# A change to a kernel

A Trainium2 kernel in raw Bass. Each change is traced through the code before it is run; then its result is given, and at the end why.

## The inputs

From the reference program:

~~~python
D_MODEL = 1024
BATCH = 1
SEQ = 512
DEPTH = 1
DEC_BATCH = 8
DEC_SEQ = 8
PAST_LEN = 4096
PAGE_SIZE = 128
RET_HEADS = 4
RET_DK = 128
RET_DV = 128
GLA_HEADS = 4
GLA_DK = 64
GLA_DV = 128
GLA_GATE_RANK = 16
GLA_GATE_NORM = 16.0
CHUNK = 64
ROPE_BASE = 10000.0
N_EXPERTS = 64
TOP_K = 8
N_GROUPS = 8
TOPK_GROUPS = 4
EXPERT_FF = 256
SHARED_FF = 256
ROUTED_SCALE = 2.5
MOE_BLOCK = 128
EPS = 1e-6
RET_QK_W = RET_HEADS * RET_DK
RET_V_W = RET_HEADS * RET_DV
GLA_QK_W = GLA_HEADS * GLA_DK
GLA_V_W = GLA_HEADS * GLA_DV
MIX_W = RET_V_W + GLA_V_W
IN_WIDTHS = (RET_QK_W, RET_QK_W, RET_V_W, RET_V_W,
             GLA_QK_W, GLA_QK_W, GLA_V_W, GLA_V_W, GLA_GATE_RANK)
IN_W = sum(IN_WIDTHS)
IN_SPLITS = tuple(int(s) for s in np.cumsum(IN_WIDTHS)[:-1])
kernel_name = "hybrid_retention_gla_moe_step"
_drawn_inputs = setup_inputs
def setup_inputs(seed: int = 0) -> dict:
    key = jax.random.key(seed)
    ks = jax.random.split(key, 32)
    f32 = jnp.float32
    def nrm(k, shape, scale):
        return jax.random.normal(k, shape, f32) * scale
    L = DEPTH
    D = D_MODEL
    return {
        "x_prompt": nrm(ks[0], (BATCH, SEQ, D), 1.0),
        "x_sample": nrm(ks[1], (DEC_BATCH, DEC_SEQ, D), 1.0),
        "state_ret": nrm(ks[2], (L, DEC_BATCH, RET_HEADS, RET_DK, RET_DV), 0.5),
        "state_gla": nrm(ks[3], (L, DEC_BATCH, GLA_HEADS, GLA_DK, GLA_DV), 1.0),
        "c_prompt": nrm(ks[4], (BATCH, D), 1.0),
        "c_sample": nrm(ks[5], (DEC_BATCH, D), 1.0),
        "w_ada": nrm(ks[6], (L, D, 6 * D), 0.2 * D ** -0.5),
        "b_ada": nrm(ks[7], (L, 6 * D), 0.02),
        "norm_pre_mix": 1.0 + nrm(ks[8], (L, D), 0.05),
        "norm_post_mix": 1.0 + nrm(ks[9], (L, D), 0.05),
        "norm_pre_ffn": 1.0 + nrm(ks[10], (L, D), 0.05),
        "norm_post_ffn": 1.0 + nrm(ks[11], (L, D), 0.05),
        "w_in": nrm(ks[12], (L, D, IN_W), D ** -0.5),
        "gla_gate_up": nrm(ks[13], (L, GLA_GATE_RANK, GLA_QK_W), GLA_GATE_RANK ** -0.5),
        "gla_gate_bias": nrm(ks[14], (L, GLA_QK_W), 0.1),
        "ret_norm_w": 1.0 + nrm(ks[15], (L, RET_HEADS, RET_DV), 0.05),
        "ret_norm_b": nrm(ks[16], (L, RET_HEADS, RET_DV), 0.02),
        "gla_norm_w": 1.0 + nrm(ks[17], (L, GLA_HEADS, GLA_DV), 0.05),
        "w_out": nrm(ks[18], (L, MIX_W, D), MIX_W ** -0.5),
        "w_router": nrm(ks[19], (L, D, N_EXPERTS), D ** -0.5),
        "router_bias": nrm(ks[20], (L, N_EXPERTS), 0.01),
        "w_exp_gate": nrm(ks[21], (L, N_EXPERTS, D, EXPERT_FF), D ** -0.5),
        "w_exp_up": nrm(ks[22], (L, N_EXPERTS, D, EXPERT_FF), D ** -0.5),
        "w_exp_down": nrm(ks[23], (L, N_EXPERTS, EXPERT_FF, D), EXPERT_FF ** -0.5),
        "w_sh_gate": nrm(ks[24], (L, D, SHARED_FF), D ** -0.5),
        "w_sh_up": nrm(ks[25], (L, D, SHARED_FF), D ** -0.5),
        "w_sh_down": nrm(ks[26], (L, SHARED_FF, D), SHARED_FF ** -0.5),
    }
def setup_inputs(seed=0):
    import zlib
    import numpy as np
    out = dict(_drawn_inputs(seed))
    spreads = {}
    factors = {'norm_post_mix': 6.328,
     'norm_pre_ffn': 2.808,
     'norm_post_ffn': 8.0,
     'ret_norm_w': 6.888,
     'ret_norm_b': 8.0,
     'gla_norm_w': 5.802}
    for name, (base, spread) in spreads.items():
        noise = np.random.default_rng([zlib.crc32(name.encode()), seed]).standard_normal(out[name].shape)
        drawn = base * np.exp(spread * noise) if base else spread * noise
        out[name] = jnp.asarray(drawn.astype(out[name].dtype))
    for name, factor in factors.items():
        out[name] = (out[name] * factor).astype(out[name].dtype)
    return out
~~~

## The kernel

This version passes the check below. Parts that the changes do not touch are left out, as marked.

~~~python
import concourse.bass as bass
from concourse import mybir
from concourse.alu_op_type import AluOpType as ALU
from contextlib import ExitStack
import numpy as np
F32 = mybir.dt.float32
F32R = mybir.dt.float32r
BF16 = mybir.dt.bfloat16
I32 = mybir.dt.int32
U32 = mybir.dt.uint32
ACT = mybir.ActivationFunctionType
AX = mybir.AxisListType
P = 128
D = 1024
KT = D // P
SEQ, SB, SS = 512, 8, 8
NS = SB * SS
N = SEQ + NS
PT = SEQ // P
NT = PT + 1
ROWS = [P] * PT + [NS]
# ... lines 22 to 32 left out
IN_W = C_GA + RANK
C_GO = C_GQ
E, G, TOPK, TOPG, FF = 64, 8, 8, 4, 256
FK = FF // P
# ... lines 37 to 39 left out
NCOND = 1 + SB
GAMMA = [1.0 - 2.0 ** (-5.0 - h) for h in range(H)]
EMPTY = 8192.0
FAR = 1.0e6
# ... lines 44 to 50 stand in the diff
AHEAD = 5
GATHER_AHEAD = 4
SPLIT = 6
PART = SPLIT // 2
INFO = 6
# ... lines 56 to 73 left out
WORK0 = PROJ0 + NT * IN_W
# ... lines 75 to 77 left out
RING_AT = [WORK0, ST0]
GU_AT = [WORK0, ST0, PROJ0, PROJ0 + NT * D]
W_COLS = (2 * KT * FF, FK * D)
# ... lines 81 to 110 left out
    half = DK // 2
# ... lines 112 to 136 left out
def hybrid_step(nc, x_prompt, x_sample, state_ret, state_gla, c_prompt, c_sample, w_ada, b_ada, norm_pre_mix,
# ... lines 138 to 141 left out
    with ctx:
        def sb(name, shape, dt=F32):
            return ctx.enter_context(nc.sbuf_tensor(name, shape, dt))
        def sem(name):
            return ctx.enter_context(nc.semaphore(name))
        def over_arena(name, at, shape, dt=F32R):
# ... lines 148 to 161 left out
        w_gu = [over_arena(f"w_gu{n}", at, [P, 2, KT, FF], F32) for n, at in enumerate(GU_AT)]
        POS0 = PROJ0 + 10 * D
        pos_tab = over_arena("pos_tab", POS0, [P, MAXC * ECOL * NT], BF16)
        OH0 = POS0 + MAXC * ECOL * NT // 2
        onehot = over_arena("onehot", OH0, [P, 2, NT, T], BF16)
        XT0 = OH0 + NT * T
# ... lines 168 to 171 left out
        def region(at, *dims, rows=P, start=0):
            n = int(np.prod(dims))
            v = arena[start:start + rows, at:at + n]
            if len(dims) == 2:
                return v.rearrange("p (a b) -> p a b", a=dims[0])
            if len(dims) == 3:
                return v.rearrange("p (a b c) -> p a b c", a=dims[0], b=dims[1])
            if len(dims) == 4:
                return v.rearrange("p (a b c d) -> p a b c d", a=dims[0], b=dims[1], c=dims[2])
            return v
        def K(name, rows=P):
            o, n = _consts[name]
            return arena[0:rows, o:o + n]
        ident = K("ident")
        proj = region(PROJ0, NT, IN_W)
        hT = region(HT0, KT, N)
# ... lines 188 to 219 left out
        PR_OFF = [0, 512, 896, 1152]
# ... lines 221 to 241 left out
        shared = region(PROJ0 + 5 * D, NT, D)
        x_raw = region(XT0 + 4 * SPLIT * T, 2, 2, T)
        HB0 = XT0 + 4 * SPLIT * T + 4 * T
        h2_buf = region(HB0, 2, D)
        w_sh = region(MOD0, KT, 2 * FF)
        w_sh_down_buf = region(MOD0 + KT * 2 * FF, FK, D)
        assert HB0 + 2 * D <= WORK0
        w_router_buf = sb("w_router_buf", [P, KT, E])
        r_bias = sb("r_bias", [P, E])
        small_at = [_consts["dret"][0]]
        def small(*dims, rows=P):
            at = small_at[0]
# ... lines 254 to 256 left out
        scores, sel, sel2, zeros = small(NT, E), small(E), small(E), small(E)
# ... lines 258 to 260 left out
        taken, taken_far = small(NT, E), small(NT, E)
        weight = region(_consts["dret_s"][0] + 1008, NT, E)
        weight_left = region(_consts["dret_s"][0] + 1008 + NT * E, NT, E)
        assert 1008 + 2 * NT * E <= _consts["seq_rows"][0] - _consts["dret_s"][0]
        wsum = small(4)
        blocks_e = small(4, rows=E)
        in_reach = small(P, rows=E)
        rowf = small(5, P, rows=1)
        tab = region(_consts["before"][0] + P, 4, P, rows=1).bitcast(I32)
        act_rows = region(MOD0 + 2 * FK * D + 4 * FK * T, 2, FF)
        silu_g = region(MOD0 + 2 * FK * D + 4 * FK * T + 2 * FF, 2, FF)
        w_dn = [region(a + W_COLS[0], FK, D) for a in RING_AT]
        x_rows = region(HB0, 2, D)
# ... lines 274 to 281 stand in the diff
        row_idx = sb("row_idx", [P, U], I32)
        slot_w = sb("slot_w", [P, U])
        ranks_low = [region(GU_AT[t % 3 if t < 3 else t - 3], 4, D) for t in range(NT)]
        ranks_mid = [region(a, 2, D) for a in (ST0 + D, WORK0 + D, WORK0 + W_COLS[0] + W_COLS[1], HT0, WORK0 + W_COLS[0])]
        ranks_high = [region(a, 2, D) for a in (ST0 + W_COLS[0], MOD0, MOD0 + 2 * D, _consts["dret"][0], HB0)]
        ffn_sum = [region(a, D) for a in (HB0 + 2 * D, POS0, _consts["dret_s"][0], WORK0, ST0)]
        assert HB0 + 3 * D <= WORK0 and POS0 + D <= XT0
        sq2 = region(WORK0 + 8 * D, D)
        bcg2 = [region(WORK0 + 9 * D, D), region(HT0 + 3 * D, D)]
        ps = ctx.enter_context(nc.psum_tensor("ps", [P, 8, 512], F32))
        s_const = sem("consts_in")
        s_cond = sem("cond_in")
        s_rows = sem("rows_in")
# ... lines 295 to 368 left out
        s_mt = sem("mix_transposed")
        s_mte = sem("mixT_ready")
        s_wout = sem("w_out_in")
        s_wo = sem("mix_psum")
        s_q1 = sem("mix_square_sum")
        s_r1 = sem("mix_rstd")
        s_x1 = sem("x1_ready")
# ... lines 376 to 378 left out
        s_h2d = [sem("h2_stored0"), sem("h2_stored1")]
        s_h2t = sem("h2_transposed")
        s_h2T = sem("h2T_ready")
        s_lg = sem("logits")
        s_sig = sem("router_scores")
        s_tk = sem("experts_taken")
        s_pos = sem("positions_block_ends_and_table_psum")
        s_blk = sem("block_counts_and_blocks_in_reach")
        s_tab = sem("table_ready")
        s_sgu = sem("shared_gate_up")
        s_ssi = sem("shared_silu")
        s_sm = sem("shared_act")
        s_sht = sem("shared_actT_psum")
        s_shte = sem("shared_actT")
        s_sy = sem("shared_psum")
        s_sye = sem("shared_ready")
        s_wgu = [sem(f"w_gate_up_in{b}") for b in range(U)]
        s_wdn = [sem(f"w_down_in{r}") for r in range(RING)]
# ... lines 397 to 423 left out
        s_yb = [sem(f"rank_rows_in{t}") for t in range(NT)]
        s_add = sem("combined")
        s_q3 = sem("ffn_square_sum")
        s_r3 = sem("ffn_rstd")
# ... lines 428 to 434 stand in the diff
            return a_prompt[0, t * P:(t + 1) * P, :] if t < PT else a_sample.rearrange("b s d -> (b s) d")
        def last_turn(eng):
            return eng.value_load(tab[0:1, 3, 0:1], min_val=-(-MIN_BLOCKS // U) - 1, max_val=-(-MAX_BLOCKS // U) - 1)
        @block.sync
        def _(sp):
# ... lines 440 to 451 left out
            sp.dma_start(mod1_bias.rearrange("p c n -> p (c n)"), b_ada[0:1, 0:2 * D]).then_inc(s_rows, 16)
            sp.dma_start(norm_mix, norm_pre_mix[0:1, :].broadcast_to([P, D])).then_inc(s_rows, 16)
# ... lines 454 to 465 left out
            sp.dma_start(gate_bias[:, :], gla_gate_bias[0:1, :].broadcast_to([P, GK_W])).then_inc(s_small, 16)
            sp.dma_start(w_router_buf[:, :, :], w_router[0].rearrange("(p k) e -> p k e", k=KT)).then_inc(s_small, 16)
            sp.dma_start(r_bias[:, :], router_bias[0:1, :].broadcast_to([P, E])).then_inc(s_small, 16)
# ... lines 469 to 476 left out
            sp.dma_start(mod2_bias.rearrange("p c n -> p (c n)"), b_ada[0:1, 2 * D:6 * D]).then_inc(s_rows, 16)
            for at, w in ((0, norm_post_mix), (2, norm_pre_ffn), (3, norm_post_ffn)):
                sp.dma_start(mod2[:, 2 * at:2 * at + 2].rearrange("p c n -> p (c n)"),
                             w[0:1, :].broadcast_to([NCOND, D])).then_inc(s_rows, 16)
# ... lines 481 to 493 left out
            for n, w in enumerate((ret_norm_w, ret_norm_b, gla_norm_w)):
                sp.dma_start(head_w[:, n], w.rearrange("a h v -> a (h v)").broadcast_to([P, RET_W])).then_inc(s_small, 16)
# ... lines 496 to 511 left out
            sp.dma_start(bc2[:, 0:3].rearrange("p c d -> p (c d)"), mod_rows[0:1, 0:3 * D].broadcast_to([P, 3 * D])).then_inc(s_bc2, 16)
            def load_x_again(t):
                if t >= 2:
                    sp.wait_ge(s_x1, t - 1)
                sp.dma_start(x_buf[0:ROWS[t], t % 2], tok_rows(x_prompt, x_sample, t)).then_inc(s_x[t % 2], 16)
            def store_h2(t):
                sp.wait_ge(s_h2, t + 1)
                sp.dma_start(h2_rows[t * P:t * P + ROWS[t], :], h2_buf[0:ROWS[t], t % 2]).then_inc(s_h2d[t % 2], 16)
            load_x_again(0)
            load_x_again(1)
            for n, w in enumerate((w_sh_gate, w_sh_up)):
                sp.dma_start(w_sh[:, :, n * FF:(n + 1) * FF],
                             w[0].rearrange("(p k) f -> p k f", k=KT)).then_inc(s_rows, 16)
            sp.dma_start(w_sh_down_buf, w_sh_down[0].rearrange("(p k) d -> p k d", k=FK)).then_inc(s_rows, 16)
# ... lines 526 to 535 left out
            for b in range(SB):
                sp.dma_start(bc2[b * SS:(b + 1) * SS, 3:6].rearrange("p c d -> p (c d)"),
                             mod_rows[1 + b:2 + b, 0:3 * D].broadcast_to([SS, 3 * D])).then_inc(s_bc2, 16)
# ... lines 539 to 543 left out
            def load_gate_up(j, b, wait):
                e = sp.value_load(tab[0:1, 2, bass.ds(j, 1)] if not isinstance(j, int) else tab[0:1, 2, j:j + 1],
                                  min_val=0, max_val=E - 1)
                if wait:
                    sp.wait_ge(s_gu, j - U + 1)
                gate = w_exp_gate[0, bass.ds(e, 1)].rearrange("a (p k) f -> (a p) k f", k=KT)
                up = w_exp_up[0, bass.ds(e, 1)].rearrange("a (p k) f -> (a p) k f", k=KT)
                sp.dma_start(w_gu[b][:, 0], gate).then_inc(s_wgu[b], 16)
                sp.dma_start(w_gu[b][:, 1], up).then_inc(s_wgu[b], 16)
            def load_down(j, b, wait):
                e = sp.value_load(tab[0:1, 2, bass.ds(j, 1)] if not isinstance(j, int) else tab[0:1, 2, j:j + 1],
                                  min_val=0, max_val=E - 1)
                if wait:
                    sp.wait_ge(s_dlo, j - RING + 1)
                down = w_exp_down[0, bass.ds(e, 1)].rearrange("a (p k) d -> (a p) k d", k=FK)
# ... lines 559 to 569 stand in the diff
            for rows, buf in kept(N, shared):
                sp.dma_start(rows, buf).then_inc(s_mst, 16)
            sp.wait_ge(s_mst, 32 + 64)
            load_gate_up(3, 3, False)
            sp.dma_start(bcg2[0], mod_rows[0:1, 3 * D:4 * D].broadcast_to([P, D])).then_inc(s_bcg, 16)
            for b in range(SB):
                sp.dma_start(bcg2[1][b * SS:(b + 1) * SS], mod_rows[1 + b:2 + b, 3 * D:4 * D].broadcast_to([SS, D])).then_inc(s_bcg, 16)
# ... lines 577 to 619 left out
            def step(ins):
                steps[0] += 1
                ins.then_inc(s_g, 1)
                g.wait_ge(s_g, steps[0])
# ... lines 624 to 688 left out
        def _(a):
            steps = [0]
            def step(ins):
                steps[0] += 1
                ins.then_inc(s_a, 1)
                a.wait_ge(s_a, steps[0])
# ... lines 695 to 745 left out
            for t in range(NT):
                R = ROWS[t]
                for half in range(2):
                    a.wait_ge(s_rtr, 2 * t + half + 1)
                    a.activation(qkT[:, 4 * half:4 * half + 4, t * P:t * P + R],
                                 ps[:, (2 * t + half) % 4].rearrange("p (k r) -> p k r", k=4)[:, :, 0:R],
                                 ACT.Copy).then_inc(s_qkT, 1)
            for h in range(H):
                a.wait_ge(s_ro, h + 1)
                a.activation(proj[:, 0:PT, C_RQ + h * DV:C_RQ + (h + 1) * DV],
                             ps[:, 6 + h % 2].rearrange("p (t v) -> p t v", t=PT), ACT.Copy).then_inc(s_roe, 1)
                a.wait_ge(s_rso, h + 1)
                a.activation(proj[0:NS, PT, C_RQ + h * DV:C_RQ + (h + 1) * DV], ps[0:NS, 2, 0:DV],
                             ACT.Copy).then_inc(s_rsoe, 1)
            a.wait_ge(s_rst, 1)
            a.activation(ret_out, ps[:, 0].rearrange("p (h v) -> p h v", h=H), ACT.Copy).then_inc(s_rste, 1)
# ... lines 762 to 781 left out
            for t in range(NT):
                R = ROWS[t]
                for n in range(2):
# ... lines 785 to 787 left out
                    a.activation(glT[:, :, n, 0:R], ps[:, 3 + n].rearrange("p (k r) -> p k r", k=4)[:, 0:3, 0:R],
                                 ACT.Copy).then_inc(s_gte, 1)
# ... lines 790 to 802 left out
                a.activation(proj[0:R, t, C_GG:C_GG + RET_W], proj[0:R, t, C_GG:C_GG + RET_W], ACT.Silu).then_inc(s_ng, 1)
            for t in range(NT):
                R = ROWS[t]
                for half in range(2):
                    a.wait_ge(s_mt, 2 * t + half + 1)
                    a.activation(hT[:, 4 * half:4 * half + 4, t * P:t * P + R],
                                 ps[:, 4 + half].rearrange("p (k r) -> p k r", k=4)[:, :, 0:R],
                                 ACT.Copy).then_inc(s_mte, 1)
            def mix_squares(t):
                R = ROWS[t]
                a.wait_ge(s_wo, t + 1)
# ... lines 814 to 817 left out
            def x1_squares(t):
                R = ROWS[t]
                a.wait_ge(s_q1, t + 1)
                a.wait_ge(s_x1, t + 1)
                a.activation(sq_junk2[0:R], x1[0:R, t], ACT.Square, accum_out=ss[0:R, 2, t:t + 1]).then_inc(s_q2, 1)
            def h2T_part(t):
                R = ROWS[t]
                for half in range(2):
                    a.wait_ge(s_h2t, 2 * t + half + 1)
# ... lines 827 to 867 stand in the diff
            def x_high(j, b):
                a.wait_ge(s_xt, j + 1)
                a.activation(xT_hi[:, b % 2], ps[:, 4:6, 0:PART * T], ACT.Copy).then_inc(s_xth, 1)
                a.activation(x_raw[:, b % 2], ps[:, 4:6, PART * T:(PART + 1) * T], ACT.Copy).then_inc(s_xtr, 1)
            def gate_up_high(j, b, part, turns):
                a.wait_ge(s_wgu[b % U], 32 * turns)
                if not (isinstance(j, int) and j < RING):
                    a.wait_ge(s_gu, j - RING + 1)
                ks = slice(part * PART, (part + 1) * PART)
                a.activation(gu_hi[b % RING][:, :, ks], w_gu[b % U][:, :, ks], ACT.Copy).then_inc(s_ghi, 1)
            def down_high(j, b, turns):
                a.wait_ge(s_wdn[b % RING], 16 * (turns * 2 + (b % U // RING - 1)))
# ... lines 880 to 891 stand in the diff
            down_high(0, 0, 1)
            gate_up_high(2, 2, 0, 1)
            def turn(i, is_last):
# ... lines 895 to 919 left out
        def _(v):
            steps = [0]
            def step(ins):
                steps[0] += 1
                ins.then_inc(s_v, 1)
                v.wait_ge(s_v, steps[0])
            def mark(ins, s, k):
                ins.then_inc(s, 1)
                v.wait_ge(s, k)
            def hT_low_part(t):
                R = ROWS[t]
                for half in range(2):
                    v.wait_ge(s_hT, 2 * t + half + 1)
                    at = (slice(None), slice(4 * half, 4 * half + 4), slice(t * P, t * P + R))
                    v.tensor_tensor(hT_lo[at], ps[:, 5 + (2 * t + half) % 3].rearrange("p (k r) -> p k r", k=4)[:, :, 0:R],
                                    hT_hi[at].bitcast(F32), ALU.subtract).then_inc(s_hTl, 1)
            def low_part(g, b):
                v.wait_ge(s_whi, g + 1)
                v.tensor_tensor(w_lo[b][:, :, :], w_in_buf, w_hi[b][:, :, :].bitcast(F32), ALU.subtract).then_inc(s_wlo, 1)
# ... lines 939 to 954 left out
            v.wait_ge(s_rows, 32)
# ... lines 956 to 1151 left out
            def residual(t):
# ... lines 1153 to 1161 left out
                mark(v.tensor_tensor(x1[0:R, t], x1[0:R, t], x_buf[0:R, t % 2], ALU.add), s_x1, t + 1)
                v.wait_ge(s_r2, t + 1)
                if t >= 2:
                    v.wait_ge(s_h2t, 2 * (t - 1))
                    v.wait_ge(s_h2d[t % 2], 16 * (t // 2))
                tmp = bc2_tmp[0:R]
                step(v.scalar_tensor_tensor(out=tmp, in0=x1[0:R, t], scalar=rstd[0:R, 2, t:t + 1], in1=bc2[0:R, o + 2],
                                            op0=ALU.mult, op1=ALU.mult))
# ... lines 1170 to 1181 stand in the diff
                for n in range(G):
                    step(v.max(out=top8[0:R, n], in_=se[:, n * 8:(n + 1) * 8]))
                step(v.tensor_tensor(gsc[0:R, TOPG:], top8[0:R, :, 0], top8[0:R, :, 1], ALU.add))
                step(v.max(out=m8[0:R], in_=gsc[0:R]))
                step(v.match_replace(out=gsc2[0:R], in_to_replace=m8[0:R], in_values=gsc[0:R], imm_value=-1.0e30))
                step(v.tensor_tensor(gsc2[0:R, TOPG:], gsc2[0:R, TOPG:], gsc[0:R, TOPG:], ALU.not_equal))
                gm = gsc2[0:R, TOPG:].unsqueeze(2).broadcast_to([R, G, E // G])
                se3 = se.rearrange("p (g n) -> p g n", g=G)
                step(v.tensor_tensor(se3, se3, gm, ALU.mult))
                step(v.tensor_scalar(gsc2[0:R, TOPG:], gsc2[0:R, TOPG:], 1.0e30, -1.0e30, ALU.mult, ALU.add))
                step(v.tensor_tensor(se3, se3, gm, ALU.add))
                step(v.max(out=m8[0:R], in_=se))
                step(v.match_replace(out=sel2[0:R], in_to_replace=m8[0:R], in_values=se, imm_value=-3.0e38))
                tk = taken[0:R, t]
                step(v.tensor_tensor(tk, sel2[0:R], se, ALU.not_equal))
                step(v.tensor_tensor(sel2[0:R], sc, tk, ALU.mult))
                step(v.tensor_reduce(wsum[0:R, 0:1], sel2[0:R], AX.X, ALU.add))
                step(v.reciprocal(wsum[0:R, 1:2], wsum[0:R, 0:1]))
                step(v.tensor_scalar(weight[0:R, t], sel2[0:R], wsum[0:R, 1:2], SCALE, ALU.mult, ALU.mult))
                step(v.tensor_tensor_scan(sel2[0:R], tk, zeros[0:R], 0.0, ALU.add, ALU.add))
                mark(v.tensor_scalar(inf[0:R, 0:E, t, 2], sel2[0:R], -1.0, None, ALU.add), s_tk, t + 1)
            for t in range(NT):
                for i in ((0, 1), (2, 3), (4, 5), (6, 7), ())[t]:
# ... lines 1205 to 1254 stand in the diff
                e = v.value_load(tab[0:1, 1, bass.ds(j, 1)] if not isinstance(j, int) else tab[0:1, 1, j:j + 1],
                                 min_val=0, max_val=E * NT * INFO)
                v.tensor_copy(info[:, b % 2], info_tab[:, bass.ds(e, NT * INFO)]).then_inc(s_oh, 1)
                v.tensor_tensor(onehot[:, b % 2], K("slot_of").unsqueeze(1).broadcast_to([P, NT, T]),
                                pos_tab[:, bass.ds(col, NT)].unsqueeze(2).broadcast_to([P, NT, T]),
                                ALU.is_equal).then_inc(s_oh, 1)
            def slot_info(j, b):
                v.wait_ge(s_info, j + 1)
                at = INFO * j if isinstance(j, int) else j * INFO
                v.tensor_copy(slot_info_kept[0:T, bass.ds(at, INFO)], ps[0:T, 7, 0:INFO]).then_inc(s_kept, 1)
                v.wait_ge(s_kept, j + 1)
                v.scalar_tensor_tensor(out=token_idx[0:T, b:b + 1], in0=slot_info_kept[0:T, bass.ds(at, 1)], scalar=EMPTY,
                                       in1=ps[0:T, 7, 1:2], op0=ALU.add, op1=ALU.add).then_inc(s_idx, 1)
            def row_and_weight(j, b):
                v.wait_ge(s_idx, j + 1)
                at = INFO * j if isinstance(j, int) else j * INFO
                v.tensor_reduce(slot_w[0:T, b:b + 1], slot_info_kept[0:T, bass.ds(at + 3, 3)], AX.X, ALU.add).then_inc(s_wt, 1)
                v.scalar_tensor_tensor(out=row_idx[0:T, b:b + 1], in0=slot_info_kept[0:T, bass.ds(at + 2, 1)], scalar=float(N),
                                       in1=token_idx[0:T, b:b + 1], op0=ALU.mult, op1=ALU.add).then_inc(s_wt, 1)
            def act(j, b):
                v.wait_ge(s_si, j + 1)
                v.tensor_tensor(act_rows[0:T, b % 2].rearrange("q (k p) -> q k p", k=FK),
                                silu_g[0:T, b % 2].rearrange("q (p k) -> q k p", k=FK),
                                ps[0:T, b % 2, FF:2 * FF].rearrange("q (p k) -> q k p", k=FK), ALU.mult).then_inc(s_act, 1)
            def act_T(j, b):
# ... lines 1280 to 1283 left out
                v.tensor_tensor(actT_lo[:, b % 2], raw, actT_hi[:, b % 2].bitcast(F32), ALU.subtract).then_inc(s_ate, 1)
            def down_low(j, b):
                v.wait_ge(s_dhi, j + 1)
                v.tensor_tensor(down_lo[:, :, :], w_dn[b % RING], down_hi[:, :, :].bitcast(F32), ALU.subtract).then_inc(s_dlo, 1)
            def gate_up_low(j, b, part):
                v.wait_ge(s_ghi, j * 2 + (part + 1))
                ks = slice(part * PART, (part + 1) * PART)
                v.tensor_tensor(gu_lo[b % U][:, :, ks], w_gu[b % U][:, :, ks], gu_hi[b % RING][:, :, ks].bitcast(F32),
                                ALU.subtract).then_inc(s_glo, 1)
            def x_low(j, b):
# ... lines 1294 to 1309 stand in the diff
            act_T(0, 0)
            slots(U, U)
            x_low(1, 1)
            down_low(0, 0)
            slot_info(U, 0)
            gate_up_low(2, 2, 0)
# ... lines 1316 to 1371 left out
        def _(pe):
# ... lines 1373 to 1383 left out
            pe.wait_ge(s_rows, 32)
# ... lines 1385 to 1471 left out
            for h in range(H):
# ... lines 1473 to 1489 left out
                for I in range(PT):
                    for J in range(I + 1):
                        at = PR_OFF[J] + (I - J) * P
# ... lines 1493 to 1618 left out
            def out_half(t, half):
                if half == 0:
# ... lines 1621 to 1623 left out
                    if t >= 2:
                        pe.wait_ge(s_x1, t - 1)
                for k in range(KT):
                    o = pe.matmul(ps[0:ROWS[t], 2 * (t % 2) + half], hT[:, k, t * P:t * P + ROWS[t]],
                                  w_out_buf[:, k, half * 512:half * 512 + 512], start=(k == 0), stop=(k == KT - 1))
                if half:
                    o.then_inc(s_wo, 1)
# ... lines 1631 to 1651 stand in the diff
            out_half(0, 0)
            out_half(0, 1)
            state_mm(0)
# ... lines 1655 to 1664 left out
            pe.wait_ge(s_mte, 2 * NT)
            state_mm(5)
            pe.wait_ge(s_gkve, 5)
# ... lines 1668 to 1732 stand in the diff
                    pe.wait_ge(s_idx, j)
                    pe.wait_ge(s_kept, j)
                for t in range(NT):
                    o = pe.matmul(ps[0:T, 7, 0:INFO], onehot[:, b % 2, t], info[:, b % 2, t * INFO:(t + 1) * INFO],
                                  start=(t == 0), stop=(t == NT - 1))
                o.then_inc(s_info, 1)
            def x_transposed(i, b):
                pe.wait_ge(s_xg[b % 2], 16 * (i * (U // 2) + (b // 2 + 1)))
                for k in range(KT):
                    bank, at = (k // PART, k % PART) if k < SPLIT else (k - SPLIT, PART)
                    o = pe.transpose(ps[:, 4 + bank, at * T:(at + 1) * T], x_rows[0:T, b % 2, k * P:(k + 1) * P],
                                     ident[0:T, 0:T])
                o.then_inc(s_xt, 1)
# ... lines 1746 to 1766 left out
            def down_mm(j, b):
# ... lines 1768 to 1770 left out
                for half in range(2):
                    for k in range(FK):
                        for n, (x, w) in enumerate(((actT_hi, down_hi), (actT_hi, down_lo), (actT_lo, down_hi))):
# ... lines 1774 to 1783 stand in the diff
            slot_info(U, U)
            def turn(i, is_last):
                for b in range(U):
                    if not is_last or b + 1 < U:
                        gate_up_mm(i * U + (b + 1), b + 1)
                    if not is_last or b + 2 < U:
                        x_transposed(i, b + 2)
# ... lines 1791 to 1825 left out
~~~

## The check

Each version is built for the chip and then run in the instruction-level simulator with its race detector on. The run must end, and the outputs must be finite and agree with the reference within bounds. A version can fail by a data race, a semaphore race, a deadlock, NaN or inf, wrong values, a read of memory that it has not written, or a refusal by the build. The simulator fills memory that was never written with NaN and refuses most reads of bytes that still belong to an earlier tile.

## Change 1, to the kernel above

~~~diff
--- before.py
+++ after.py
@@ -44,7 +44,7 @@
 T = 112
 MAXC = -(-N // T)
 MAX_BLOCKS = E + N * TOPK // T
-MIN_BLOCKS = -(-N * TOPK // T)
+MIN_BLOCKS = E
 ECOL = E + 1
 U = 4
 RING = 2
@@ -274,8 +274,10 @@
         y_rows = region(_consts["dret"][0], 2, D)
         sh_act = region(XT0, NT, FF)
         sh_silu = region(XT0 + NT * FF, 2, FF)
-        sh_actT = region(XT0 + (NT + 2) * FF, NT, FK, P)
-        assert (2 * NT + 2) * FF <= HB0 - XT0
+        sh_actT = [region(HB0 + 2 * D + t * FF, FK, P) for t in range(PT)] + [region(HB0 - 2 * T, FK, NS)]
+        assert HB0 + 2 * D + PT * FF <= WORK0 and (NT + 2) * FF <= HB0 - XT0
+        chunk_at = sb("chunk_at", [P, MAXC])
+        chunks_used = sb("chunks_used", [E, MAXC])
         info = sb("info", [P, 2, NT * INFO], BF16)
         slot_info_kept = sb("slot_info_kept", [P, INFO * (MAX_BLOCKS + U)])
         token_idx = sb("token_idx", [P, U], I32)
@@ -428,7 +430,10 @@
         s_fin = sem("out_ready")
         s_out = sem("outputs_stored")
         GS_BANK, GO_BANK = (5, 0), (7, 1)
-        SY_BANK = (0, 6)
+        SY_BANK = (0, 2)
+        SGU_BANK = (5, 3)
+        RT_BANK = (4, 4, 4, 2, 4)
+        SHT_BANK = (6, 7, 6, 6, 5)
         GKV_BANK = (6, 6, 6, 6, 6, 5, 5, 5)
         block = ctx.enter_context(nc.Block())
         def tok_rows(a_prompt, a_sample, t):
@@ -559,11 +564,13 @@
                 sp.dma_start(w_dn[b % RING], down).then_inc(s_wdn[b % RING], 16)
             for rows, buf in kept(0, x1):
                 sp.dma_start(rows, buf).then_inc(s_mst, 16)
+            sp.wait_ge(s_wo, NT)
+            for n, w in enumerate((w_exp_gate, w_exp_up)):
+                sp.dma_start(w_gu[0][:, n], w[0, 0:1].rearrange("a (p k) f -> (a p) k f", k=KT)).then_inc(s_wgu[0], 16)
+            sp.dma_start(w_dn[0], w_exp_down[0, 0:1].rearrange("a (p k) d -> (a p) k d", k=FK)).then_inc(s_wdn[0], 16)
             sp.wait_ge(s_tab, 1)
-            sp.wait_ge(s_wo, NT)
-            for j in range(RING):
-                load_gate_up(j, j, False)
-                load_down(j, j, False)
+            load_gate_up(1, 1, False)
+            load_down(1, 1, False)
             sp.wait_ge(s_mst, 32 + 32)
             load_gate_up(2, 2, False)
             sp.wait_ge(s_sye, NT)
@@ -827,41 +834,41 @@
                     a.activation(hT[:, 4 * half:4 * half + 4, t * P:t * P + R],
                                  ps[:, 6 + half].rearrange("p (k r) -> p k r", k=4)[:, :, 0:R],
                                  ACT.Copy).then_inc(s_h2T, 1)
+            def router_sigmoid(t):
+                R = ROWS[t]
+                a.wait_ge(s_lg, t + 1)
+                a.activation(scores[0:R, t], ps[0:R, RT_BANK[t], t * E:(t + 1) * E], ACT.Sigmoid).then_inc(s_sig, 1)
             def shared_silu(t):
                 R = ROWS[t]
-                a.wait_ge(s_lg, t + 1)
-                a.activation(scores[0:R, t], ps[0:R, 6, 0:E], ACT.Sigmoid).then_inc(s_sig, 1)
                 a.wait_ge(s_sgu, t + 1)
                 if t >= 2:
                     a.wait_ge(s_sm, t - 1)
-                a.activation(sh_silu[0:R, t % 2], ps[0:R, 4 + t % 2, 0:FF], ACT.Silu).then_inc(s_ssi, 1)
+                a.activation(sh_silu[0:R, t % 2], ps[0:R, SGU_BANK[t % 2], 0:FF], ACT.Silu).then_inc(s_ssi, 1)
+            def shared_T(t):
+                R = ROWS[t]
+                a.wait_ge(s_sht, t + 1)
+                a.activation(sh_actT[t][:, :, 0:R], ps[:, SHT_BANK[t], 0:FK * P].rearrange("p (k r) -> p k r", k=FK)[:, :, 0:R],
+                             ACT.Copy).then_inc(s_shte, 1)
+            def shared_out(t):
+                R = ROWS[t]
+                a.wait_ge(s_sy, t + 1)
+                a.activation(shared[0:R, t].rearrange("p (c n) -> p c n", c=2), ps[0:R, SY_BANK[t % 2]:SY_BANK[t % 2] + 2],
+                             ACT.Copy).then_inc(s_sye, 1)
             for t in range(NT):
                 mix_squares(t)
                 if t >= 2:
                     h2T_part(t - 2)
                 x1_squares(t)
-                if t >= 3:
-                    shared_silu(t - 3)
+                if t in (2, 3):
+                    router_sigmoid(t - 2)
+            router_sigmoid(2)
+            h2T_part(3)
+            shared_silu(0)
+            router_sigmoid(3)
+            h2T_part(4)
+            router_sigmoid(4)
+            shared_silu(1)
             shared_silu(2)
-            h2T_part(3)
-            shared_silu(3)
-            h2T_part(4)
-            shared_silu(4)
-            def shared_T(t):
-                R = ROWS[t]
-                a.wait_ge(s_sht, t + 1)
-                a.activation(sh_actT[:, t, :, 0:R], ps[:, 2 + t % 2, 0:FK * P].rearrange("p (k r) -> p k r", k=FK)[:, :, 0:R],
-                             ACT.Copy).then_inc(s_shte, 1)
-            def shared_out(t):
-                R = ROWS[t]
-                a.wait_ge(s_sy, t + 1)
-                a.activation(shared[0:R, t].rearrange("p (c n) -> p c n", c=2), ps[0:R, SY_BANK[t % 2]:SY_BANK[t % 2] + 2],
-                             ACT.Copy).then_inc(s_sye, 1)
-            shared_T(0)
-            for t in range(1, NT):
-                shared_T(t)
-                shared_out(t - 1)
-            shared_out(NT - 1)
             def silu(j, b):
                 a.wait_ge(s_gu, j + 1)
                 a.activation(silu_g[0:T, b % 2], ps[0:T, b % 2, 0:FF], ACT.Silu).then_inc(s_si, 1)
@@ -880,12 +887,22 @@
                 if not (isinstance(j, int) and j < 1):
                     a.wait_ge(s_y, j)
                 a.activation(down_hi[:, :, :], w_dn[b % RING], ACT.Copy).then_inc(s_dhi, 1)
-            a.wait_ge(s_tab, 1)
-            a.wait_ge(s_sye, NT)
             gate_up_high(0, 0, 0, 1)
+            shared_T(0)
+            shared_T(1)
+            shared_out(0)
             gate_up_high(0, 0, 1, 1)
+            shared_out(1)
+            shared_T(2)
+            shared_out(2)
+            shared_silu(3)
+            shared_silu(4)
+            shared_T(3)
+            shared_T(4)
+            gate_up_high(1, 1, 0, 1)
+            shared_out(3)
             x_high(0, 0)
-            gate_up_high(1, 1, 0, 1)
+            shared_out(4)
             silu(0, 0)
             gate_up_high(1, 1, 1, 1)
             x_high(1, 1)
@@ -1170,12 +1187,14 @@
                 mark(v.tensor_tensor(h2_buf[0:R, t % 2].rearrange("q (k p) -> q k p", k=KT),
                                      tmp.rearrange("q (p k) -> q k p", k=KT),
                                      bc2[0:R, o + 1].rearrange("q (p k) -> q k p", k=KT), ALU.add), s_h2, t + 1)
-            def route(t):
+            def shared_act(t):
                 R = ROWS[t]
                 v.wait_ge(s_ssi, t + 1)
                 mark(v.tensor_tensor(sh_act[0:R, t].rearrange("q (k p) -> q k p", k=FK),
                                      sh_silu[0:R, t % 2].rearrange("q (p k) -> q k p", k=FK),
-                                     ps[0:R, 4 + t % 2, FF:2 * FF].rearrange("q (p k) -> q k p", k=FK), ALU.mult), s_sm, t + 1)
+                                     ps[0:R, SGU_BANK[t % 2], FF:2 * FF].rearrange("q (p k) -> q k p", k=FK), ALU.mult), s_sm, t + 1)
+            def route(t):
+                R = ROWS[t]
                 v.wait_ge(s_sig, t + 1)
                 sc, se = scores[0:R, t], sel[0:R]
                 step(v.tensor_tensor(se, sc, r_bias[0:R], ALU.add))
@@ -1205,50 +1224,55 @@
                     state_step(i)
                     if i + 1 < 2 * H:
                         v_of_state(i + 1)
+                if t == 1:
+                    v.wait_ge(s_mt, 2 * NT)
+                    step(v.memset(pos_tab[:, :], -FAR))
+                    for c in range(MAXC):
+                        step(v.memset(chunk_at[:, c:c + 1], -float(c * T)))
                 residual(t)
-                if t >= 3:
-                    route(t - 3)
-            for t in range(2, NT):
-                route(t)
+                if t in (2, 3):
+                    route(t - 2)
+            route(2)
+            shared_act(0)
+            route(3)
+            shared_act(1)
+            route(4)
+            shared_act(2)
             piece = [inf[:, 0:E, :, 3 + c].rearrange("p e t -> p t e") for c in range(3)]
+            step(v.tensor_scalar(taken_far[:, :, :], taken[:, :, :], FAR, -FAR, ALU.mult, ALU.add))
             step(v.tensor_copy(piece[0], weight[:, :, :]))
             step(v.tensor_tensor(weight_left[:, :, :], weight[:, :, :], piece[0], ALU.subtract))
-            step(v.tensor_copy(piece[1], weight_left[:, :, :]))
-            step(v.tensor_tensor(piece[2], weight_left[:, :, :], piece[1], ALU.subtract))
-            pt = pos_tab[:, :].rearrange("p (c e t) -> p c e t", c=MAXC, e=ECOL)
-            step(v.memset(pos_tab[:, :], -FAR))
-            step(v.tensor_scalar(taken_far[:, :, :], taken[:, :, :], FAR, -FAR, ALU.mult, ALU.add))
             v.wait_ge(s_pos, 1)
+            cnt, nb = blocks_e[:, 0:1], blocks_e[:, 1:2]
+            step(v.tensor_copy(cnt, ps[0:E, 4, NT * E:NT * E + 1]))
+            step(v.tensor_scalar(chunks_used[:, 1:], chunk_at[0:E, 1:], cnt, 0.0, ALU.add, ALU.is_gt))
+            step(v.tensor_reduce(nb, chunks_used[:, 1:], AX.X, ALU.add))
+            mark(v.tensor_scalar(nb, nb, 1.0, None, ALU.add), s_blk, 1)
             step(v.tensor_tensor(taken_far[:, :, :], taken_far[:, :, :],
                                  ps[:, 4, 0:NT * E].rearrange("p (t e) -> p t e", t=NT), ALU.add))
-            for c in range(MAXC):
-                step(v.tensor_scalar(pt[:, c, 0:E, :].rearrange("p e t -> p t e"), taken_far[:, :, :], -float(c * T), None, ALU.add))
-            cnt, nb = blocks_e[:, 0:1], blocks_e[:, 1:2]
-            step(v.tensor_copy(cnt, ps[0:E, 5, 0:1]))
-            step(v.tensor_scalar(nb, cnt, 0.0, None, ALU.is_gt))
-            for c in range(1, MAXC):
-                o = v.scalar_tensor_tensor(out=nb, in0=cnt, scalar=float(c * T), in1=nb, op0=ALU.is_gt, op1=ALU.add)
-                if c < MAXC - 1:
-                    step(o)
-                else:
-                    mark(o, s_blk, 1)
+            pt = pos_tab[:, :].rearrange("p (c e t) -> p c e t", c=MAXC, e=ECOL)
+            step(v.tensor_copy(piece[1], weight_left[:, :, :]))
             v.wait_ge(s_pos, 2)
-            step(v.tensor_copy(blocks_e[:, 2:3], ps[0:E, 5, 8:9]))
+            step(v.tensor_copy(blocks_e[:, 2:3], ps[0:E, 7, 300:301]))
             mark(v.tensor_scalar(in_reach[:, :], K("count", E), blocks_e[:, 2:3], None, ALU.is_ge), s_blk, 2)
+            for t in range(NT):
+                step(v.tensor_tensor(pt[:, :, 0:E, t], taken_far[:, t].unsqueeze(1).broadcast_to([P, MAXC, E]),
+                                     chunk_at[:, :].unsqueeze(2).broadcast_to([P, MAXC, E]), ALU.add))
             v.wait_ge(s_pos, 3)
             e_row, c_row, n_row = rowf[:, 0], rowf[:, 1], rowf[:, 2]
-            step(v.tensor_copy(e_row, ps[0:1, 3, 0:P]))
-            step(v.tensor_tensor(c_row, K("count", 1), ps[0:1, 3, P:2 * P], ALU.subtract))
+            step(v.tensor_copy(e_row, ps[0:1, 7, 0:P]))
+            step(v.tensor_tensor(c_row, K("count", 1), ps[0:1, 7, P:2 * P], ALU.subtract))
             step(v.tensor_scalar(c_row, c_row, float(MAXC - 1), None, ALU.min))
             step(v.scalar_tensor_tensor(out=c_row, in0=c_row, scalar=float(ECOL), in1=e_row, op0=ALU.mult, op1=ALU.add))
             step(v.tensor_scalar(tab[:, 0], c_row, float(NT), None, ALU.mult))
             step(v.tensor_scalar(tab[:, 1], e_row, float(NT * INFO), None, ALU.mult))
             step(v.tensor_scalar(tab[:, 2], e_row, float(E - 1), None, ALU.min))
-            step(v.tensor_copy(rowf[:, 3, 0:1], ps[0:1, 3, 2 * P:2 * P + 1]))
+            step(v.tensor_copy(rowf[:, 3, 0:1], ps[0:1, 7, 2 * P:2 * P + 1]))
             step(v.tensor_scalar(n_row, K("count", 1), float(U), rowf[:, 3, 0:1], ALU.mult, ALU.is_lt))
             step(v.tensor_reduce(rowf[:, 4, 0:1], n_row, AX.X, ALU.add))
             step(v.tensor_scalar(rowf[:, 4, 0:1], rowf[:, 4, 0:1], -1.0, None, ALU.add))
             mark(v.tensor_copy(tab[:, 3, 0:1], rowf[:, 4, 0:1]), s_tab, 1)
+            step(v.tensor_tensor(piece[2], weight_left[:, :, :], piece[1], ALU.subtract))
             def slots(j, b):
                 col = v.value_load(tab[0:1, 0, bass.ds(j, 1)] if not isinstance(j, int) else tab[0:1, 0, j:j + 1],
                                    min_val=0, max_val=(MAXC * ECOL - 1) * NT)
@@ -1294,16 +1318,20 @@
                 v.wait_ge(s_xth, j + 1)
                 v.wait_ge(s_xtr, j + 1)
                 v.tensor_tensor(xT_lo[:, b % 2], ps[:, 4:6, 0:PART * T], xT_hi[:, b % 2].bitcast(F32), ALU.subtract).then_inc(s_xtl, 1)
-            v.wait_ge(s_sye, NT)
-            v.wait_ge(s_h2d[0], 48)
-            v.wait_ge(s_h2d[1], 32)
-            for j in range(U):
-                slots(j, j)
-                slot_info(j, j)
+            slots(0, 0)
+            gate_up_low(0, 0, 0)
+            slot_info(0, 0)
+            shared_act(3)
+            slots(1, 1)
+            gate_up_low(0, 0, 1)
+            slot_info(1, 1)
+            shared_act(4)
+            slots(2, 2)
+            slot_info(2, 2)
             row_and_weight(0, 0)
-            gate_up_low(0, 0, 0)
-            gate_up_low(0, 0, 1)
             x_low(0, 0)
+            slots(3, 3)
+            slot_info(3, 3)
             gate_up_low(1, 1, 0)
             act(0, 0)
             gate_up_low(1, 1, 1)
@@ -1631,21 +1659,46 @@
             def h2_transposed(t):
                 pe.wait_ge(s_h2, t + 1)
                 transpose_rows(lambda k: h2_buf[0:ROWS[t], t % 2, k * P:(k + 1) * P], t, 6, s_h2t, s_h2T, 2)
-            def router_and_shared(t):
+            def router(t):
                 R = ROWS[t]
                 pe.wait_ge(s_h2T, 2 * t + 2)
-                if t < NT - 2:
-                    pe.wait_ge(s_h2T, 2 * t + 4 if t < 2 else 2 * t + 2)
-                if t:
+                if t in (1, 2):
                     pe.wait_ge(s_sig, t)
+                elif t == 3:
+                    pe.wait_ge(s_x1, 4)
+                elif t == 4:
+                    pe.wait_ge(s_sig, 3)
                 for k in range(KT):
-                    o = pe.matmul(ps[0:R, 6, 0:E], hT[:, k, t * P:t * P + R], w_router_buf[:, k, :], start=(k == 0), stop=(k == KT - 1))
+                    o = pe.matmul(ps[0:R, RT_BANK[t], t * E:(t + 1) * E], hT[:, k, t * P:t * P + R], w_router_buf[:, k, :],
+                                  start=(k == 0), stop=(k == KT - 1))
                 o.then_inc(s_lg, 1)
+            def shared_gate_up(t):
+                R = ROWS[t]
                 if t >= 2:
                     pe.wait_ge(s_sm, t - 1)
                 for k in range(KT):
-                    o = pe.matmul(ps[0:R, 4 + t % 2], hT[:, k, t * P:t * P + R], w_sh[:, k], start=(k == 0), stop=(k == KT - 1))
+                    o = pe.matmul(ps[0:R, SGU_BANK[t % 2]], hT[:, k, t * P:t * P + R], w_sh[:, k], start=(k == 0), stop=(k == KT - 1))
                 o.then_inc(s_sgu, 1)
+            def shared_transposed(t):
+                R = ROWS[t]
+                pe.wait_ge(s_sm, t + 1)
+                if t == 2:
+                    pe.wait_ge(s_shte, 1)
+                elif t == 3:
+                    pe.wait_ge(s_shte, 3)
+                for k in range(FK):
+                    o = pe.transpose(ps[:, SHT_BANK[t], k * P:k * P + R], sh_act[0:R, t, k * P:(k + 1) * P], ident[0:R, 0:R])
+                o.then_inc(s_sht, 1)
+            def shared_down(t):
+                R = ROWS[t]
+                pe.wait_ge(s_shte, t + 1)
+                if t >= 2:
+                    pe.wait_ge(s_sye, t - 1)
+                for half in range(2):
+                    for k in range(FK):
+                        o = pe.matmul(ps[0:R, SY_BANK[t % 2] + half], sh_actT[t][:, k, 0:R],
+                                      w_sh_down_buf[:, k, half * 512:half * 512 + 512], start=(k == 0), stop=(k == FK - 1))
+                o.then_inc(s_sy, 1)
             for t in range(3):
                 mixed_transposed(t)
             pe.wait_ge(s_wout, 16)
@@ -1668,65 +1721,50 @@
             h2_transposed(0)
             out_half(3, 0)
             state_mm(6)
+            router(0)
             out_half(3, 1)
             h2_transposed(1)
             state_mm(7)
-            pe.wait_ge(s_rows, 16 * 9)
-            router_and_shared(0)
             out_half(4, 0)
+            router(1)
             out_half(4, 1)
             pe.wait_ge(s_gkve, 2 * H)
-            pe.wait_ge(s_sig, 1)
             h2_transposed(2)
-            router_and_shared(1)
-            router_and_shared(2)
-            pe.wait_ge(s_sig, 3)
+            pe.wait_ge(s_rows, 16 * 9)
+            shared_gate_up(0)
+            router(2)
             h2_transposed(3)
-            router_and_shared(3)
-            pe.wait_ge(s_sig, 4)
+            pe.wait_ge(s_h2T, 8)
+            router(3)
             h2_transposed(4)
-            router_and_shared(4)
-            def shared_transposed(t):
-                R = ROWS[t]
-                pe.wait_ge(s_sm, t + 1)
-                if t >= 2:
-                    pe.wait_ge(s_shte, t - 1)
-                for k in range(FK):
-                    o = pe.transpose(ps[:, 2 + t % 2, k * P:k * P + R], sh_act[0:R, t, k * P:(k + 1) * P], ident[0:R, 0:R])
-                o.then_inc(s_sht, 1)
-            def shared_down(t):
-                R = ROWS[t]
-                pe.wait_ge(s_shte, t + 1)
-                if t >= 2:
-                    pe.wait_ge(s_sye, t - 1)
-                for half in range(2):
-                    for k in range(FK):
-                        o = pe.matmul(ps[0:R, SY_BANK[t % 2] + half], sh_actT[:, t, k, 0:R],
-                                      w_sh_down_buf[:, k, half * 512:half * 512 + 512], start=(k == 0), stop=(k == FK - 1))
-                o.then_inc(s_sy, 1)
+            shared_gate_up(1)
+            router(4)
+            shared_gate_up(2)
+            pe.wait_ge(s_h2T, 2 * NT)
+            shared_transposed(0)
+            shared_transposed(1)
+            pe.wait_ge(s_x1, NT)
+            shared_down(0)
             pe.wait_ge(s_sig, NT)
-            shared_transposed(0)
-            for t in range(1, NT):
-                shared_transposed(t)
-                if t < NT - 1:
-                    shared_down(t - 1)
             pe.wait_ge(s_tk, NT)
             for t in range(NT):
                 for u in range(t):
                     pe.matmul(ps[:, 4, t * E:(t + 1) * E], K("ones"), taken[:, u], start=(u == 0), stop=False)
                 pe.matmul(ps[:, 4, t * E:(t + 1) * E], K("before"), taken[:, t], start=(t == 0), stop=True)
             for t in range(NT):
-                o = pe.matmul(ps[0:E, 5, 0:1], taken[:, t], K("ones")[:, 0:1], start=(t == 0), stop=(t == NT - 1))
+                o = pe.matmul(ps[0:E, 4, NT * E:NT * E + 1], taken[:, t], K("ones")[:, 0:1], start=(t == 0), stop=(t == NT - 1))
             o.then_inc(s_pos, 1)
-            shared_down(NT - 2)
+            shared_down(1)
             pe.wait_ge(s_blk, 1)
-            pe.matmul(ps[0:E, 5, 8:9], K("upto", E), blocks_e[:, 1:2], start=True, stop=True).then_inc(s_pos, 1)
-            pe.wait_ge(s_shte, NT)
+            pe.matmul(ps[0:E, 7, 300:301], K("upto", E), blocks_e[:, 1:2], start=True, stop=True).then_inc(s_pos, 1)
+            shared_transposed(2)
+            shared_down(2)
             pe.wait_ge(s_blk, 2)
-            pe.matmul(ps[0:1, 3, 0:P], K("ones", E)[:, 0:1], in_reach, start=True, stop=True)
-            pe.matmul(ps[0:1, 3, P:2 * P], blocks_e[:, 1:2], in_reach, start=True, stop=True)
-            pe.matmul(ps[0:1, 3, 2 * P:2 * P + 1], blocks_e[:, 1:2], K("ones", E)[:, 0:1], start=True, stop=True).then_inc(s_pos, 1)
-            shared_down(NT - 1)
+            pe.matmul(ps[0:1, 7, 0:P], K("ones", E)[:, 0:1], in_reach, start=True, stop=True)
+            pe.matmul(ps[0:1, 7, P:2 * P], blocks_e[:, 1:2], in_reach, start=True, stop=True)
+            pe.matmul(ps[0:1, 7, 2 * P:2 * P + 1], blocks_e[:, 1:2], K("ones", E)[:, 0:1], start=True, stop=True).then_inc(s_pos, 1)
+            pe.wait_ge(s_sye, 2)
+            shared_gate_up(3)
             def slot_info(j, b):
                 pe.wait_ge(s_oh, j * 2 + 2)
                 if not (isinstance(j, int) and j < 1):
@@ -1774,10 +1812,18 @@
                             o = pe.matmul(ps[0:T, 2 + half], x[:, b % 2, k], w[:, k, half * 512:half * 512 + 512],
                                           start=(k == 0 and n == 0), stop=(k == FK - 1 and n == 2))
                 o.then_inc(s_y, 1)
+            slot_info(0, 0)
+            shared_gate_up(4)
+            slot_info(1, 1)
+            shared_transposed(3)
+            shared_transposed(4)
+            shared_down(3)
+            slot_info(2, 2)
+            pe.wait_ge(s_shte, NT)
+            x_transposed(0, 0)
+            shared_down(4)
+            slot_info(3, 3)
             pe.wait_ge(s_sye, NT)
-            for j in range(U):
-                slot_info(j, j)
-            x_transposed(0, 0)
             gate_up_mm(0, 0)
             act_transposed(0, 0)
             x_transposed(0, 1)
~~~

### Trace

1. Hunks in order.
 - `MIN_BLOCKS = E` (64; formerly ceil(576*8/112) = 42).
 - `sh_actT` becomes a list of five; `chunk_at` and `chunks_used` are new.
 - `SY_BANK` is (0,2); `SGU_BANK`, `RT_BANK` and `SHT_BANK` are new.
 - sync: expert 0 weights load before `s_tab`.
 - scalar: sigmoid is split from silu; the shared work is interleaved with the expert prologue.
 - vector: `shared_act` is split from `route`; the table arithmetic is reordered; the waits on `s_sye` and `s_h2d` leave.
 - tensor: the new order, with count, reach and table in banks 4 and 7.

2. Block count. `nb` = 1 + the number of c in 1..5 with cnt > 112c. MAXC = ceil(576/112) = 6. An expert with zero tokens now has one block, so the sum is at least 64. MAX_BLOCKS = 64 + 4608//112 = 64 + 41 = 105. The sum of max(1, ceil(n/112)) is at most 64 + floor(4608/112), so it fits. `last_turn` has minimum 64/4 - 1 = 15. Expert 0 always owns block 0, which justifies loading `w[0, 0:1]` early. An empty block compares positions of about -FAR, giving empty slots that were already handled for partially filled blocks.

3. `chunks_used[:,1:] = (chunk_at + cnt) > 0`, with chunk_at = -112c: true when cnt > 112c. `chunk_at` is written in `if t == 1`, all six columns, before its reads, each through `step`. `cnt` is a [E,1] scalar. Columns 1..5 of `chunks_used` are written before the reduce, and column 0 is never read.

4. `pos_tab` memset at t==1. It lies at PROJ0+10*1024, and proj spans NT*IN_W, so proj data overlaps. The line `v.wait_ge(s_mt, 2*NT)` waits for all mix transposes, the last tensor reads of proj rows. Does state work still read proj after this? `state_step` and `v_of_state(i+1)` run on, and `state_mm` is on the tensor queue; their operands are left out. POS0 offset 10240 lies in row block 10240/IN_W. With IN_W = 4*512 + 2*256 + 2*512 + 16 = 3600, that is t=2, inside columns 3040 and up. pos_tab takes 6*65*5/2 = 975 floats: offsets 10240 to 11215, so row t=2, columns 3040 to 3600 and t=3, columns 0 to 415. Samples live in t=4, so the per-sample state updates do not use it. The prompt reads end before mixing is transposed. The memset closes on `s_mt`.

5. `sh_actT[t]` for t<4 is at HB0+2D+t*256; `ffn_sum[0]` at HB0+2D comes later. The fifth is at HB0-2T, 128 wide. HB0-2T = XT0+4*6*T+2T, the second half of `x_raw` (region XT0+24T, size 4T; x_raw[1] is the last 2T). FK*NS = 128 ≤ 224. x_raw[1] is first written by `x_high(1,1)`, after scalar `silu(0,0)`. That waits `s_gu` 1, and the tensor engine's `gate_up_mm(0,0)` follows `pe.wait_ge(s_sye, NT)`, so shared_down(4) has read it. Ordered.

6. `sh_act` at XT0, 5*256 = 1280, and `sh_silu` up to XT0+1792. xT buffers start at XT0 too; xT_hi is written by `x_high(0,0)`. x_high(0,0) waits `s_xt` 1, raised by x_transposed(0,0) after tensor issued shared_transposed(4) and waited `s_shte` NT. So every transpose read of sh_act is complete. sh_silu[1]: shared_act(3) and (4) read it on vector; shared_transposed(4) waits `s_sm` 5. Ordered. The assertion (5+2)*256 = 1792 ≤ HB0-XT0 = 28*112 = 3136 holds. XT0 = OH0 + NT*T leaves onehot apart.

7. HB0+2D+PT*256 = HB0+3D ≤ WORK0: the older assert already holds the same bound.

8. `x_rows` sits at HB0 over `h2_buf`. Removed: `v.wait_ge(s_h2d...)`, on vector. x_rows is written by the gather on gpsimd, left out, which also needs h2_rows stored. Did that queue rely on vector's wait through `s_idx`? The gather awaits `token_idx`, raised in slot_info after the removed waits. Without them, no printed wait on `s_h2d` orders the gather after all the DRAM stores `h2_rows` from sync, unless gpsimd waits on its own. Sync: store_h2 precedes the `wait_ge(s_tab,1)`, but that is issue order only. Indirectly: residual(t≥2) waits `s_h2d[t%2] ≥ 16*(t//2)`: t=4 waits s_h2d[0] ≥ 32, t=3 waits s_h2d[1] ≥ 16. So stores 0,1,2 are covered, but 3 and 4 (s_h2d[1]=32, s_h2d[0]=48) are covered by no printed wait on `s_h2d`. The gpsimd stream is left out (577 to 688), and it is unaltered by the diff.

9. Is a gpsimd-side wait shown? No. The `kept` stores are of x1 and shared only. The gather of slot 0 also writes x_rows over h2_buf, which the tensor transposes h2_transposed(3), (4) read; those complete before `s_h2T`, then routing, then tables, so that side is closed. On the DRAM side gpsimd's own waits are in unseen lines.

10. `v.wait_ge(s_sye, NT)` was also removed. Which vector writes came after it? Among them `info`, slot_info, gu_lo, onehot and x_low. `gu_lo` and `gu_hi` addresses are left out; in the before version they followed all shared matmuls, so they may lie over hT or w_sh. Scalar's `gate_up_high(0,0,0,1)` now precedes shared_T(0), and before it followed `s_sye`. act_rows is at MOD0+2*FK*D+..., where w_sh (MOD0, 8*512 = 4096) and w_sh_down (MOD0+4096, 2048) reside. MOD0+4096+4*2*112 = MOD0+4992 lies inside w_sh_down; act(0,0) follows `s_si`, after `s_sye` NT, ordered. `down_hi`/`actT` are near MOD0 too: `down_high(0,0,1)` comes after silu(0,0) on scalar, ordered as well.

11. gu_hi[0] is written before the shared matmuls of tiles 3 and 4. `gate_up_high(0,0,0,1)` comes after shared_silu(2) and waits only s_wgu. If gu_hi[0] lay in HT0, router and gate_up(3),(4) would break; its address is unprinted. Its size is 2*6*256 = 3072; hT is 8*576 = 4608.

12. Early expert 0 load: w_gu[0] at WORK0 and w_dn[0] follow `wait_ge(s_wo, NT)`, the same guard as before; s_tab formerly added router completion. WORK0 buffers could include w_out, closed by s_wo, or x1 temporaries such as sq_junk2, whose place is left out. s_wo NT fires before vector's residual(4) and scalar's x1_squares(4). This is unseen.

13. PSUM: router columns. RT_BANK (4,4,4,2,4), columns t*64. router(0): is bank 4 free? The hT evacuations of mixed transposes used 4 and 5; out_half waits `s_mte` earlier, and the tensor engine waits `s_mte, 2*NT`. router(1) waits `s_sig` 1 and router(2) `s_sig` 2, so no collision with sigmoid. router(3) in bank 2: out_half(3) used banks 2,3; `s_x1` 4 means vector read them, and scalar mix_squares(3) precedes s_q1 and hence x1. router(4) in bank 4 waits s_sig 3. Then positions overwrite bank 4 after `s_sig` NT.

14. SGU bank 5: the last GKV use is guarded by `s_gkve 2*H`. Bank 3: shared_gate_up(1) follows router(3), which waited x1(3). shared_gate_up(2) in 5 waits `s_sm` 1; silu(0) precedes sm. shared_gate_up(3) in bank 3 waits `s_sm` 2, and `s_sye` 2 for shared_out(1) from banks 2,3. shared_down(1) into 2,3: s_shte 2; bank 3's act(1) reads end with `s_sm` 2, bank 2's sigmoid(3) with s_sig NT.

15. shared_down(0) into 0,1: `s_x1` NT covers out_half(4). shared_down(2) waits `s_sye` 1. shared_down(3) into 2,3: s_sye 2, `s_shte` 4; bank 3's gate_up(3) is read by act(3) before `s_sm` 4. SHT 6,7: `s_h2T` 2*NT. t=2 bank 6 waits s_shte 1, t=3 s_shte 3; t=4 bank 5 follows act(4), which read it.

16. Bank 7: shared_T(1) reads it while tensor writes column 300? shared_down(1) waited `s_shte` 2. Then row tables write bank 7 after `s_blk` 2, where 300 was read. slot_info(0) waits `s_oh` 2, after table reads.
 x_transposed(0,0) writes 4 and 5: bank 5 waits `s_shte` NT. Bank 4's taken_far read precedes slots.

17. Cyclic waits. Vector's shared_act(3) needs silu(3), scalar after shared_out(2); that needs shared_down(2) and gate_up(3), before slot_info(0). Tensor slot_info(1) needs `s_kept` 1, before shared_act(3). gate_up_low(0,0,1) waits s_ghi 2, which scalar raises after shared_out(0), tensor having done shared_down(0). shared_T(3) and (4) need shared_act(4), after slot_info(1): tensor slot_info(1) precedes shared_transposed(3). slot_info(2) on tensor follows shared_down(3), needing shared_T(3). x_low(0,0) follows slot_info(2): scalar x_high(0,0) needs shared_out(3), fine. gate_up_high(1,1,0) only needs DMA. No cycle.

18. `piece[2]` is written after `s_tab`, before slots copy info on the same queue through `step`. `inf` earlier pieces precede. `weight_left` survives: region dret_s+1008+NT*E. Ordered.

19. Weighing: every printed order closes. The riskiest new access is the gather of h2_rows without vector's h2d wait; gpsimd's own waits are in lines not printed, and residual covers only tiles 0 to 2. No visible fault is certain, and the careful re-banking favours a pass, with a data race as the alternative.

Verdict before the run: it passes the check (chance of passing: 66 in 100).

### Result

The version passed the check. It also gave the right result on a Trainium2 chip.

## Why change 1 passed

A near version failed with a data race:

~~~text
PsumBankConflict: PSUM bank conflict (core 0): Activation READ(ps) and the earlier PE WRITE(ps) both use PSUM bank 6, partitions 0-31, and nothing orders them: the earlier instruction is PE instruction #2185 and engine Activation is only synchronized with PE instructions through #2183.
Prior Instruction I-5057 :  PE Matmult out=[dt.float32@ps_set+3456:[[4096, 128], [1, 128]]] in=[dt.float32@arena_set:[[51056, 128], [1, 128]], dt.float32@arena_set+23711:[[51056, 128], [1, 128]]] start_tensor_calc=True stop_tensor_calc=True is_transpose=True tile_size=(128, 128) tile_position=(0, 0)  update:S[shared_actT_psum]++1
[cut]
~~~

From that version to this one (the hunks that bear on the fault; 5 others are left out):

~~~diff
--- before.py
+++ after.py
@@ -433,5 +433,6 @@
         SY_BANK = (0, 2)
         SGU_BANK = (5, 3)
-        RT_BANK, SHT_BANK = 4, 6
+        RT_BANK = (4, 4, 4, 2, 4)
+        SHT_BANK = (6, 7, 6, 6, 5)
         GKV_BANK = (6, 6, 6, 6, 6, 5, 5, 5)
         block = ctx.enter_context(nc.Block())
@@ -847,6 +848,5 @@
                 R = ROWS[t]
                 a.wait_ge(s_sht, t + 1)
-                at = t % 2 * FF
-                a.activation(sh_actT[t][:, :, 0:R], ps[:, SHT_BANK, at:at + FK * P].rearrange("p (k r) -> p k r", k=FK)[:, :, 0:R],
+                a.activation(sh_actT[t][:, :, 0:R], ps[:, SHT_BANK[t], 0:FK * P].rearrange("p (k r) -> p k r", k=FK)[:, :, 0:R],
                              ACT.Copy).then_inc(s_shte, 1)
             def shared_out(t):
@@ -1677,9 +1683,10 @@
                 R = ROWS[t]
                 pe.wait_ge(s_sm, t + 1)
-                if t >= 2:
-                    pe.wait_ge(s_shte, t - 1)
+                if t == 2:
+                    pe.wait_ge(s_shte, 1)
+                elif t == 3:
+                    pe.wait_ge(s_shte, 3)
                 for k in range(FK):
-                    at = t % 2 * FF + k * P
-                    o = pe.transpose(ps[:, SHT_BANK, at:at + R], sh_act[0:R, t, k * P:(k + 1) * P], ident[0:R, 0:R])
+                    o = pe.transpose(ps[:, SHT_BANK[t], k * P:k * P + R], sh_act[0:R, t, k * P:(k + 1) * P], ident[0:R, 0:R])
                 o.then_inc(s_sht, 1)
             def shared_down(t):
@@ -1731,8 +1738,8 @@
             router(3)
             h2_transposed(4)
-            pe.wait_ge(s_x1, PT)
             shared_gate_up(1)
             router(4)
             shared_gate_up(2)
+            pe.wait_ge(s_h2T, 2 * NT)
             shared_transposed(0)
             shared_transposed(1)
@@ -1813,5 +1820,5 @@
             shared_down(3)
             slot_info(2, 2)
-            pe.wait_ge(s_sm, NT)
+            pe.wait_ge(s_shte, NT)
             x_transposed(0, 0)
             shared_down(4)
~~~

The weakest place is the back-to-back pair `shared_transposed(0)` and `shared_transposed(1)`. Neither waits on `s_shte`, so the second writes while scalar's `shared_T(0)` may read the first.

What keeps it right is `SHT_BANK = (6, 7, 6, 6, 5)`: the two use banks 6 and 7. Both are free of the h2 evacuations by then: `router(4)` has already waited for `s_h2T` 10, and `pe.wait_ge(s_h2T, 2 * NT)` repeats that wait.

The near version had one bank, 6, with `at = t % 2 * FF`. The message's write starts at 3456 = 6*512 + 384, and 384 = 256 + 128, so t is odd and k=1. Tile 3 is excluded, since `shared_down(2)` has already waited for `s_shte` 3; the write is therefore tile 1's last transpose, #2185. The reader is `shared_T(0)`: it waits `s_sht` 1 and so is synchronized only through #2183, tile 0's last, while `shared_T(1)` waits `s_sht` 2, which #2185 itself raises.

Disjoint columns do not help. The Trainium skill's PSUM page says a TensorE write and a ScalarE access collide per bank and 32-partition quadrant, even at different addresses.

Later reuse is ordered. Tile 2 waits `s_shte` 1 and tile 3 waits `s_shte` 3. Tile 4 uses bank 5 after `s_sm` 5. `pe.wait_ge(s_shte, NT)` precedes `x_transposed(0, 0)`, which writes banks 4 and 5. The near version on a chip: not run.

The trace in hindsight. The forecast was right. Step 15 decided it, listing banks 6 and 7 and the waits, but it did not state that tile 1 is issued with no wait on `shared_T(0)`, which is why the bank differs.

Step 6 is false: "sh_silu[1]: shared_act(3) and (4) read it". The index is `t % 2`, so tile 4 reads `sh_silu[0]`; the `s_sm` 5 wait still covers both.

Step 9, "so that side is closed", checked only the transposes; the DMA stores of tiles 3 and 4 also read `h2_buf`.

Step 11 is false in the word router: "router and gate_up(3),(4) would break". `router_sigmoid(4)` precedes `gate_up_high(0, 0, 0, 1)` on scalar and waits `s_lg` 5, so every router matmul is finished; only the gate_up reads of tiles 3 and 4 remained open.

Step 17 is false in "shared_T(3) and (4) need shared_act(4)". `shared_T(3)` needs `shared_act(3)`, through `s_sm` 4, and not `shared_act(4)`; the finding of no cycle stands.

Steps 4, 8, 9, 10, 11 and 12 rested on left-out lines. The pass shows no reported fault from the gather, from `gu_hi`'s place or from the early expert 0 load; gpsimd's own waits for the gather stay unprinted.

To carry over. When a change moves PSUM outputs between banks, check each adjacent pair of TensorE writes for a reader of the first that the second does not wait for. Splitting columns within one bank does not separate the engines.
